# A change to a kernel

A Trainium2 kernel in raw Bass. Each change is traced through the code before it is run; then its result is given, and at the end why.

## The inputs

From the reference program:

~~~python
D_MODEL = 1024
BATCH = 1
SEQ = 256
DEPTH = 2
CHUNK = 64
N_MIXERS = 2
POOL_WINDOWS = (2, 4, 8, 16)
N_POOL_GROUPS = len(POOL_WINDOWS)
POOL_GROUP_DIM = D_MODEL // N_POOL_GROUPS
HEAD_DIM = 64
N_HEADS = D_MODEL // HEAD_DIM
Q_BLOCK = 128
D_FF_DENSE = ((8 * D_MODEL // 3 + 127) // 128) * 128
N_EXPERTS = 8
TOP_K = 2
D_FF_EXPERT = 7 * D_MODEL // 2
RMS_EPS = 1e-6
N_POOL_LAYERS = (DEPTH + 1) // 2
N_ATTN_LAYERS = DEPTH // 2
N_DENSE_LAYERS = (DEPTH + 1) // 2
N_MOE_LAYERS = DEPTH // 2
NEG_INF = -1e30
kernel_name = "hybrid_pool_fox_moe_trunk"
_drawn_inputs = setup_inputs
def setup_inputs(seed: int = 0) -> dict:
    key = jax.random.key(seed)
    ks = jax.random.split(key, 16)
    D, H = D_MODEL, N_HEADS
    def nrm(k, shape, fan_in):
        return jax.random.normal(k, shape, jnp.float32) * (fan_in ** -0.5)
    x = jax.random.normal(ks[0], (BATCH, SEQ, D), jnp.float32)
    norm_g = 1.0 + 0.05 * jax.random.normal(ks[1], (DEPTH, 4, D), jnp.float32)
    pool_w = nrm(ks[2], (N_POOL_LAYERS, N_POOL_GROUPS, POOL_GROUP_DIM, POOL_GROUP_DIM), POOL_GROUP_DIM)
    pool_scale = 1.0 + 0.1 * jax.random.normal(ks[3], (N_POOL_LAYERS, D), jnp.float32)
    attn_w_in = nrm(ks[4], (N_ATTN_LAYERS, D, 3 * D + H), D)
    attn_b_f = 3.0 + 0.5 * jax.random.normal(ks[5], (N_ATTN_LAYERS, H), jnp.float32)
    attn_w_out = nrm(ks[6], (N_ATTN_LAYERS, D, D), D)
    ffn_w_gate = nrm(ks[7], (N_DENSE_LAYERS, D, D_FF_DENSE), D)
    ffn_w_up = nrm(ks[8], (N_DENSE_LAYERS, D, D_FF_DENSE), D)
    ffn_w_down = nrm(ks[9], (N_DENSE_LAYERS, D_FF_DENSE, D), D_FF_DENSE)
    moe_w_router = nrm(ks[10], (N_MOE_LAYERS, D, N_EXPERTS), D)
    moe_w_gate = nrm(ks[11], (N_MOE_LAYERS, N_EXPERTS, D, D_FF_EXPERT), D)
    moe_w_up = nrm(ks[12], (N_MOE_LAYERS, N_EXPERTS, D, D_FF_EXPERT), D)
    moe_w_down = nrm(ks[13], (N_MOE_LAYERS, N_EXPERTS, D_FF_EXPERT, D), D_FF_EXPERT)
    return {"x": x, "norm_g": norm_g, "pool_w": pool_w, "pool_scale": pool_scale,
            "attn_w_in": attn_w_in, "attn_b_f": attn_b_f, "attn_w_out": attn_w_out,
            "ffn_w_gate": ffn_w_gate, "ffn_w_up": ffn_w_up, "ffn_w_down": ffn_w_down,
            "moe_w_router": moe_w_router, "moe_w_gate": moe_w_gate,
            "moe_w_up": moe_w_up, "moe_w_down": moe_w_down}
def setup_inputs(seed=0):
    import zlib
    import numpy as np
    out = dict(_drawn_inputs(seed))
    spreads = {}
    factors = {}
    for name, (base, spread) in spreads.items():
        noise = np.random.default_rng([zlib.crc32(name.encode()), seed]).standard_normal(out[name].shape)
        drawn = base * np.exp(spread * noise) if base else spread * noise
        out[name] = __import__('jax').numpy.asarray(drawn.astype(out[name].dtype))
    for name, factor in factors.items():
        out[name] = (out[name] * factor).astype(out[name].dtype)
    return out
~~~

## The kernel

This version passes the check below. Parts that the changes do not touch are left out, as marked.

~~~python
from contextlib import ExitStack, nullcontext
import numpy as np
import concourse.bass as bass
from concourse import mybir
P = 128
D = 1024
KB = D // P
T = 256
TB = T // P
HALF = 512
POOL_WINDOWS = (2, 4, 8, 16)
POOL_G = len(POOL_WINDOWS)
H = 16
HD = D // H
# ... lines 15 to 20 left out
E = 8
# ... lines 22 to 25 left out
UNIT = 2048
RAW_SLOTS = 10
EXTRA_SLOTS = 5
# ... lines 29 to 31 left out
QK_U0 = V_U0 + 4
# ... lines 33 to 35 left out
PAIRS = E // 2
# ... lines 37 to 45 left out
LAST_YG = 10
# ... lines 47 to 60 left out
    for tb in range(TB):
        for i, to in enumerate((sel, sel2)):
# ... lines 63 to 65 left out
    for tb in range(TB):
# ... lines 67 to 74 left out
    for tb in range(TB):
# ... lines 76 to 83 left out
def is_pair(p, n):
    return isinstance(p, int) and p == n
# ... lines 86 to 89 left out
def trunk(nc, x_d, norm_g, pool_w, pool_scale, w_in, b_f, w_out, ffn_gate, ffn_up, ffn_down,
# ... lines 91 to 98 left out
    with ExitStack() as ctx:
        def sb(name, shape, dt=f32):
            return ctx.enter_context(nc.sbuf_tensor(name, shape, dt))
        def sem(name):
            return ctx.enter_context(nc.semaphore(name))
        with nc.sbuf_tensor("order", [P, 8], f32) as order, nc.sbuf_tensor("order_i", [P, 8], u32) as order_i:
            pass
# ... lines 106 to 108 left out
        root_t = sb("root_t", [P, 8, TB])
        rstd = sb("rstd", [P, 8, TB])
        gain_t6 = sb("gain_t6", [P, KB])
        bf = sb("bf", [H, 1])
        with nc.sbuf_tensor("raw_lo", [P, RAW_SLOTS, UNIT], f32r) as raw_lo:
            pass
        raw = sb("raw", [P, RAW_SLOTS, UNIT])
        w_hi = sb("w_hi", [P, SPLIT_SLOTS, UNIT], f32r)
        x = sb("x", [P, TB, D])
        xn = sb("xn", [P, TB, D])
# ... lines 119 to 124 stand in the diff
            pass
        with nc.sbuf_tensor("raw_h_lo", [P, UNIT], f32r) as raw_h_lo:
            pass
        with nc.sbuf_tensor("pool_y", [P, TB, D], f32) as pool_y:
            pass
        h_lo = sb("h_lo", [P, KB, T], f32r)
        with nc.sbuf_tensor("o_hi", [P, KB, T], f32r) as o_hi:
            pass
        y = sb("y", [P, TB, D])
        with nc.sbuf_tensor("gain", [P, 2, D], f32) as gain:
            pass
        h_b = sb("h_b", [P, KB, CAP_B])
        aT_b = sb("aT_b", [P, HALF])
        gain_last = sb("gain_last", [P, D])
# ... lines 139 to 141 left out
        with nc.sbuf_tensor("aT_b2", [P, HALF], f32) as aT_b2:
            pass
        aT_hi = sb("aT_hi", [P, HALF], f32r)
        aT_lo = sb("aT_lo", [P, HALF], f32r)
        with nc.sbuf_tensor("small_w", [P, KB, H + E], f32) as small_w:
            pass
# ... lines 148 to 152 left out
        with nc.sbuf_tensor("bands", [P, POOL_G, 3 * P], f32) as bands, \
                nc.sbuf_tensor("scale", [P, D], f32) as scale:
            pass
        with ExitStack() as attn:
            def sa(name, shape, dt=f32):
                return attn.enter_context(nc.sbuf_tensor(name, shape, dt))
            with nc.sbuf_tensor("w_hi_q", [P, UNIT], f32r) as w_hi_q:
                pass
            qk = sa("qk", [P, 2 * T])
# ... lines 162 to 172 left out
            with nc.sbuf_tensor("w_hi_h", [P, UNIT], f32r) as w_hi_h:
                pass
            head_row = sa("head_row", [LO_ROW + H, H, P], f32r)
            with nc.sbuf_tensor("silu_w", [P, HALF], f32) as silu_w, nc.sbuf_tensor("act_w", [P, HALF], f32) as act_w, \
                    nc.sbuf_tensor("aT_hi_w", [P, HALF], f32r) as aT_hi_w, \
                    nc.sbuf_tensor("aT_lo_w", [P, HALF], f32r) as aT_lo_w:
                pass
            with nc.sbuf_tensor("h_whole", [P, KB, T], f32) as h_whole:
                pass
            o_lo = sa("o_lo", [P, KB, T], f32r)
            with nc.sbuf_tensor("norm_rows", [KB, P], f32) as norm_rows, nc.sbuf_tensor("ident8", [KB, KB], f32) as ident8:
                pass
            with nc.sbuf_tensor("w_hi_v", [P, UNIT], f32r) as w_hi_v:
# ... lines 186 to 213 left out
        with nc.sbuf_tensor("raw_extra_lo", [P, EXTRA_SLOTS - 1, UNIT], f32r) as raw_extra_lo:
            pass
        raw_extra = sb("raw_extra", [P, EXTRA_SLOTS - 1, UNIT])
        bank = [ctx.enter_context(nc.psum_tensor(f"bank{i}", [P, HALF], f32)) for i in range(8)]
# ... lines 218 to 223 left out
        def last_out(tb, half):
            return bank[(3, 5, 6, 7)[2 * tb + half]][:, :]
# ... lines 226 to 228 left out
        unit_used = sem("unit_used")
# ... lines 230 to 253 left out
        sqrt_done = sem("sqrt_done")
        gain_in = [sem("gain_in0"), sem("gain_in1")]
        out_in = sem("out_in")
        sq_done = sem("sq_done")
# ... lines 258 to 264 left out
        yg_done = sem("yg_done")
        x_done = sem("x_done")
# ... lines 267 to 271 left out
        small_hi = sem("small_hi")
        small_lo = sem("small_lo")
        f_psum = sem("f_psum")
        fz_done = sem("fz_done")
        fe_done = sem("fe_done")
# ... lines 277 to 282 stand in the diff
        mx_done = sem("mx_done")
        exp_done = sem("exp_done")
        p_done = sem("p_done")
        pT_psum = sem("pT_psum")
# ... lines 287 to 306 left out
        he_hi_done = sem("he_hi_done")
        he_lo_done = sem("he_lo_done")
        ye_act = sem("ye_act")
        ye_dve = sem("ye_dve")
# ... lines 311 to 316 stand in the diff
        landed, on_slot = [], [0] * RAW_SLOTS
        for u in range(MOE_U0):
            on_slot[u % RAW_SLOTS] += 32 if QK_U0 <= u < OUT_U0 else 16
            landed.append(on_slot[u % RAW_SLOTS])
# ... lines 321 to 394 left out
        def sq_at(n, tb):
            if n == 0:
                return tb + 1
            if n == 7:
                return 20 + 2 * tb + 2
            before, pre = 2 + 6 * ((n - 1) // 2), n % 2 == 0
            if n < 3 or n > 4:
                return before + (4 + tb + 1 if pre else 2 * tb + 2)
            return before + 3 * tb + (3 if pre else 2)
# ... lines 404 to 414 left out
            return tb_of(b) + 1 if phase == 1 else 2 + 4 * (phase - 2) + b + 1
        def tb_of(b):
            return b // 2
        def input_bank(phase, b):
# ... lines 419 to 424 stand in the diff
            def rows(w, first, blocks, col, n):
                return w[first * P:(first + blocks) * P, col:col + n].rearrange("(b p) n -> p b n", p=P)
            def row_pairs(w, first):
                return w[first * P:(first + 2) * P, :].rearrange("(p b) n -> p (b n)", b=2)[:, None, :]
            def load(u, src, n):
                if u >= RAW_SLOTS:
                    sp.wait_ge(unit_used, u - RAW_SLOTS + 1)
                sp.dma_start(part(raw, u % RAW_SLOTS, n), src).then_inc(raw_in[u % RAW_SLOTS], 16)
            for tb in range(TB):
                sp.dma_start(x[:, tb, :], x_d[0, tb * P:(tb + 1) * P, :]).then_inc(x_in[tb], 16)
            sp.dma_start(bands[:, :, :], bands_d).then_inc(bands_in, 16)
            load(0, pool_w[0].rearrange("g (b p) n -> p (g b) n", p=P), FG)
            sp.dma_start(scale[:, :], pool_scale.to_broadcast([P, D])).then_inc(scale_in, 16)
            sp.dma_start(gain[:, 1, :], norm_g[0, 1:2, :].to_broadcast([P, D])).then_inc(pool_gain_in, 16)
            sp.dma_start(consts[:, :], consts_d).then_inc(consts_in, 16)
            sp.dma_start(gain_t[:, :], norm_g[0, 2, :].rearrange("(k p) -> p k", p=P),
# ... lines 441 to 443 left out
            sp.dma_start(small_w[:, :, 0:H],
                         w_in[0, :, 3 * D:3 * D + H].rearrange("(k p) n -> p k n", p=P)).then_inc(small_in, 16)
# ... lines 446 to 449 left out
            sp.dma_start(bf[:, :], b_f.rearrange("o h -> h o")).then_inc(small_in, 16)
# ... lines 451 to 461 left out
            for j in range(H // 2):
                u = QK_U0 + j
                sp.wait_ge(unit_used, u - RAW_SLOTS + 1)
                for i in range(2):
                    sp.dma_start(part(raw, u % RAW_SLOTS, T)[:, :, i * P:(i + 1) * P],
                                 rows(w_in[0], 0, KB, i * D + j * P, P)).then_inc(raw_in[u % RAW_SLOTS], 16)
# ... lines 468 to 471 left out
            def raw_free(p, j):
                pair, at = divmod(j, PAIR_UNITS)
                if at < ROUND_UNITS:
                    sp.wait_ge(unit_used, p * ROUND_UNITS + (pair * ROUND_UNITS + MOE_U0 + at + 1))
                else:
                    sp.wait_ge(b_used, p * (2 * ROUND_UNITS) + (pair * 2 * ROUND_UNITS + used_b(0, at)))
            def load_e(p, j, src, n):
# ... lines 479 to 481 left out
                elif EXPERT_RING[j] < RAW_SLOTS:
                    sp.wait_ge(unit_used, MOE_U0 - RAW_SLOTS + EXPERT_RING[j] + 1)
                else:
                    sp.wait_ge(*[(unit_used, OUT_U0), (unit_used, OUT_U0 + 1), (unit_used, MOE_U0), (x_done, 6),
                                 (x_done, 6)][EXPERT_RING[j] - RAW_SLOTS])
                sp.dma_start(blocks_of(raw_slot(s), n), src).then_inc(raw_in[s], 16)
            def expert_a(p, e, ahead=0):
                at = ahead * 2 * ROUND_UNITS
                gate_e, up_e, down_e = matrix(moe_gate, e), matrix(moe_up, e), matrix(moe_down, e)
                for s in range(-1, N_BG):
# ... lines 492 to 501 left out
                    if s >= 0 and halves_a(s) == 2:
                        for u in range(2):
                            load_e(p, at + j_down(s, 1) + u, row_pairs(down_e, KB * s + 4 + 2 * u), UNIT)
            def expert_b(p, e):
                gate_e, up_e, down_e = matrix(moe_gate, e), matrix(moe_up, e), matrix(moe_down, e)
                for s in range(-1, N_BG):
                    if s < N_BG - 1:
                        n, blocks = b_cols(s + 1), KB // units_b(s + 1)
                        for u in range(units_b(s + 1)):
                            load_e(p, j_gate_b(s + 1) + u, rows(gate_e, blocks * u, blocks, (s + 1) * D, n), n)
                        for u in range(units_b(s + 1)):
                            load_e(p, j_up_b(s + 1) + u, rows(up_e, blocks * u, blocks, (s + 1) * D, n), n)
                    if s >= 0:
                        for u in range(units_b(s)):
                            load_e(p, j_down_b(s) + u, row_pairs(down_e, KB * s + 2 * u), UNIT)
            def of_table(at):
                return sp.value_load(rtab_i[0:1, bass.ds(at, 1)], min_val=0, max_val=E - 1)
            expert_a(0, 0)
            sp.wait_ge(rtab_done, 1)
            pairs = sp.value_load(rtab_i[0:1, 0:1], min_val=PAIRS, max_val=PAIRS + X_PAIRS)
            with sp.Fori(0, pairs) as p:
# ... lines 523 to 534 stand in the diff
                sc.wait_ge(raw_in[source], arrived)
                if used is not None:
                    sc.wait_ge(unit_used, used)
                nc.scalar.activation(to, raw_slot(source), ACT.Copy).then_inc(hi_ready, 1)
            def hi(u):
                split_hi(hi_slot(u), slot_of(u), landed[u], hi_free(u))
            def squares(n, tb):
                if n:
                    sc.wait_ge(x_done, n - 2 + tb + 1)
                if n == 6 and tb == 1:
                    sc.wait_ge(x_front, 1)
                    sc.wait_ge(sq_done, sq_at(6, 0))
                nc.scalar.activation(ye[:, :] if n == 6 else xn[:, tb, :], x[:, tb, :], ACT.Square,
                                     accum_out=sums[:, n, tb, 0:1]).then_inc(sq_done, 1)
            def post_squares(n, tb, source, ready, squared, after=None):
                sc.wait_ge(*ready)
                for half in range(2):
                    if half == 1 and after is not None:
                        sc.wait_ge(yg_done, after)
                    nc.scalar.activation(squared(tb, half), source(tb, half), ACT.Square,
                                         accum_out=sums[:, n, tb, half:half + 1]).then_inc(sq_done, 1)
            def in_xn(tb, half):
                return xn[:, tb, half * HALF:(half + 1) * HALF]
# ... lines 558 to 561 left out
            def input_hi(phase, blocks=range(TB)):
                for b in [2 * tb + i for tb in blocks for i in range(2)]:
                    sc.wait_ge(tr_done, 4 * phase + b + 1)
                    nc.scalar.activation(input_part(h_hi, phase, b), bank_blocks(phase, b),
                                         ACT.Copy).then_inc(h_hi_done, 1)
            def gained(k, columns, tb):
                return nc.scalar.activation(h_whole[:, k, tb * P:(tb + 1) * P], columns, ACT.Copy, scale=gain_t[:, k:k + 1])
            def pooled_squares(tb):
                for half in range(2):
                    sc.wait_ge(y_done, 2 * tb + half + 1)
                    nc.scalar.activation(in_v(tb, half), in_y(tb, half), ACT.Square,
                                         accum_out=sums[:, 1, tb, half:half + 1]).then_inc(sq_done, 1)
            def dense_hi(tb):
# ... lines 575 to 578 left out
                nc.scalar.activation(h_hi[:, :, tok], h_whole[:, :, tok], ACT.Copy).then_inc(h_hi_done, 1)
# ... lines 580 to 586 left out
            for half in range(2):
                cols = slice(half * HALF, (half + 1) * HALF)
                nc.scalar.activation(xn[:, 0, cols], x[:, 0, cols], ACT.Copy, scale=rstd[:, 0, 0:1]).then_inc(xn_half, 1)
# ... lines 590 to 593 left out
            for b in (2, 3):
                sc.wait_ge(tr_done, b + 1)
                for i in range(4):
                    k = 4 * (b - 2) + i
                    step = nc.scalar.activation(h_whole[:, k, P:T], bank[b][:, i * P:(i + 1) * P], ACT.Copy,
                                                scale=gain_t0[:, k:k + 1])
# ... lines 600 to 621 left out
            def silu_dense(s, tb):
# ... lines 623 to 631 left out
                else:
                    nc.scalar.activation(silu_d[tb][:, :], bank[tb][:, :], ACT.Silu,
                                         scale=rstd[:, 2, tb:tb + 1]).then_inc(silu_done, 1)
            def aT_high(to, q):
                sc.wait_ge(aT_psum, q)
                nc.scalar.activation(to[:, :], bank[2][:, :], ACT.Copy).then_inc(aT_hi_done, 1)
            def aT_high_dense(s, tb):
# ... lines 639 to 642 left out
                elif s > 0:
                    sc.wait_ge(unit_used, u_down(s - 1) + units_f(s - 1))
                nc.scalar.activation(aT_dense(s, tb)[0][:, :], bank[2 + tb][:, :], ACT.Copy).then_inc(aT_hi_done, 1)
# ... lines 646 to 677 left out
            nc.scalar.activation(fe[:, :], fe[:, :], ACT.Exp, scale=-1.0).then_inc(fe_done, 1)
            sc.wait_ge(fe_done, 1)
            nc.scalar.activation(fl[:, :], fe[:, :], ACT.Ln, bias=1.0).then_inc(fl_done, 1)
            for half in range(2):
                sc.wait_ge(unit_used, V_U0 + half + 3)
                for tb in range(TB):
                    nc.scalar.activation(v[:, tb, half * HALF:(half + 1) * HALF], bank[4 + 2 * tb + half][:, :],
                                         ACT.Copy).then_inc(v_done, 1)
                if half == 0:
                    hi(QK_U0 + 1)
            def pT_copy(j):
                for i in range(2):
                    sc.wait_ge(pT_psum, 2 * j + i + 1)
                    if j > 0:
                        sc.wait_ge(o_psum, j)
                    nc.scalar.activation(pT[:, i, :], bank[4 + i][:, 0:3 * P], ACT.Copy).then_inc(pT_done, 1)
            def out_hi(j):
                sc.wait_ge(o_psum, j + 1)
# ... lines 696 to 705 stand in the diff
                for i in range(2):
                    for b in range(TB):
                        sc.wait_ge(mx_done, 2 * j + i + 1)
                        nc.scalar.activation(logit[:, i, b * P:(2 * b + 1) * P], logit[:, i, b * P:(2 * b + 1) * P],
                                             ACT.Exp, bias=nmx[:, j, 2 * i + b:2 * i + b + 1],
                                             accum_out=den[:, j, 2 * i + b:2 * i + b + 1]).then_inc(exp_done, 1)
            hi(OUT_U0 + 2)
            pT_copy(H // 2 - 1)
            out_hi(H // 2 - 1)
            hi(OUT_U0 + 3)
            def attn_out(tb, half):
                return bank[(3, 7, 1, 2)[2 * tb + half]][:, :]
            hi(MOE_U0)
            sc.wait_ge(eps_done, 1)
            nc.scalar.activation(root_t[:, 6, 1:2], root_t[:, 7, 0:1], ACT.Sqrt).then_inc(sqrt_done, 1)
            post_squares(5, 0, attn_out, (y0_psum, 3), in_xn, after=7)
            for half in range(2):
                sc.wait_ge(*((out_half, 1), (unit_used, MOE_U0))[half])
                nc.scalar.activation(in_xn(1, half), attn_out(1, half), ACT.Square,
                                     accum_out=sums[:, 5, 1, half:half + 1]).then_inc(sq_done, 1)
                if half == 0:
                    sc.wait_ge(sq_done, sq_at(5, 1) - 1)
# ... lines 728 to 730 left out
            sc.wait_ge(sq_done, sq_at(5, 1))
            nc.scalar.activation(root_t[:, 5, 0:1], sums[:, 5, 1, 1:2], ACT.Sqrt, scale=1.0 / D,
                                 bias=root_t[:, 6, 0:1]).then_inc(sqrt_done, 1)
            def residual_copied(tb):
                for b in (2 * tb, 2 * tb + 1):
                    sc.wait_ge(tr_done, 4 * 3 + b + 1)
                    nc.scalar.activation(input_part(x_t, 3, b), bank_blocks(3, b), ACT.Copy).then_inc(x_t_done, 1)
# ... lines 738 to 740 left out
            sc.wait_ge(sq_done, sq_at(6, 1))
            sc.wait_ge(x_done, 6)
            nc.scalar.activation(root_t[:, 5, :], sums[:, 6, :, 0], ACT.Sqrt, scale=1.0 / D,
                                 bias=root_t[:, 7, 0:1]).then_inc(sqrt_done, 1)
            for j in range(1, 3):
                hi(MOE_U0 + j)
            def he_hi(p, ahead=0):
                for i in range(2):
                    sc.wait_ge(he_psum, p * 3 + (3 * ahead + i + 1))
                    nc.scalar.activation(h_e[:, 0, 4 * i:4 * i + 4, :], bank_blocks(3, 6 + i),
                                         ACT.Copy).then_inc(he_hi_done, 1)
# ... lines 752 to 757 left out
            def pair(p):
# ... lines 759 to 769 left out
                def silu_halves(s):
                    for h in range(halves_a(s)):
                        sc.wait_ge(unit_used, used(last_gate(s)))
                        sc.wait_ge(act_done, q0 + (2 * s - 1 + h if s else 0))
                        nc.scalar.activation(silu_a[h][:, :], bank[gate_bank[h]][:, :], ACT.Silu).then_inc(silu_done, 1)
                def aT_high_a(s, h):
                    if h == 1:
                        sc.wait_ge(unit_used, used(j_down(s, 0) + 1))
                    elif s > 0:
                        sc.wait_ge(unit_used, used(j_down(s - 1, 1) + 1))
# ... lines 780 to 782 left out
                for s in range(N_BG):
                    hi_to(min(before_transpose(s) + 2, ROUND_UNITS - 1))
                    aT_high_a(s, 0)
                    if s == 1:
                        sc.wait_ge(gT_psum, p * 2 + 1)
                        nc.scalar.activation(gselT[:, :], bank[3][:, 0:T], ACT.Copy).then_inc(gT_done, 1)
# ... lines 789 to 794 left out
                nc.scalar.activation(h_b[:, :, :], bank[6][:, :].rearrange("p (k c) -> p k c", c=CAP_B),
                                     ACT.Copy).then_inc(h_b_done, 1)
                sc.wait_ge(unit_used, used(ROUND_UNITS - 1))
                nc.scalar.activation(ye[:, 0:HALF], bank[4][:, :], ACT.Copy).then_inc(ye_act, 1)
                for s in range(N_BG):
# ... lines 800 to 803 left out
                    if s == 0:
                        sc.wait_ge(gT_psum, p * 2 + 2)
                        nc.scalar.activation(gselT[:, :], bank[3][:, 0:T], ACT.Copy).then_inc(gT_done, 1)
                if is_pair(p, PAIRS - 1):
                    sc.wait_ge(pairs_done, 1)
                    pairs[0] = pair_count(sc, rtab_i)
                with pair_follows(sc, p, pairs):
# ... lines 811 to 816 stand in the diff
                    hi_e(ROUND_UNITS + 2)
                    hi_e(ROUND_UNITS + 3)
            for p in range(PAIRS):
                pair(p)
# ... lines 821 to 837 stand in the diff
            def link(ins):
                steps[0] += 1
                ins.then_inc(dve, 1)
                ve.wait_ge(dve, steps[0])
# ... lines 842 to 845 left out
            def lo(u):
                split_lo(hi_slot(u), slot_of(u), u + 1 - WHOLE_UNITS)
            def lo_half(u, half):
                cols = slice(half * (UNIT // 2), (half + 1) * (UNIT // 2))
# ... lines 850 to 854 left out
            def root(n, first, blocks=1):
                m, m4, r, t, p = (root_t[:, i, first:first + blocks] for i in range(5))
                total = sums[:, n, first:first + blocks, 0]
                ve.wait_ge(sq_done, sq_at(n, first + blocks - 1))
# ... lines 859 to 874 left out
                last = nc.vector.scalar_tensor_tensor(rstd[:, n, first:first + blocks], p, -15.0 / 16, r,
# ... lines 876 to 882 left out
            def quick_root(n, first, blocks, sqrt_at, mean=False):
                m, half_m, r, t, s = (root_t[:, i, first * (blocks > 1):first * (blocks > 1) + blocks] for i in (0, 1, 2, 3, 5))
                total = sums[:, n, first:first + blocks, 0]
                ve.wait_ge(sq_done, sq_at(n, first + blocks - 1))
                if n % 2:
                    link(nc.vector.tensor_tensor(total, total, sums[:, n, first:first + blocks, 1], ALU.add))
                if mean:
                    nc.vector.tensor_scalar(m, total, 1.0 / D, EPS, ALU.mult, ALU.add).then_inc(mean_done, 1)
                link(nc.vector.tensor_scalar(half_m, total, -0.5 / D, -0.5 * EPS, ALU.mult, ALU.add))
                ve.wait_ge(sqrt_done, sqrt_at)
# ... lines 893 to 899 left out
            def gain_landed(n):
                ve.wait_ge(gain_in[n % 2], 16 * (n // 2 - (1 if n % 2 == 0 else 0)))
            def norm_x(n, tb):
                gain_landed(n)
                nc.vector.scalar_tensor_tensor(xn[:, tb, :], x[:, tb, :], rstd[:, n, tb:tb + 1],
                                               gain[:, n % 2, :], ALU.mult, ALU.mult).then_inc(xn_done, 1)
            def add_normed(n, tb, scaled):
                nc.vector.scalar_tensor_tensor(x[:, tb, :], scaled[:, tb, :], rstd[:, n, tb:tb + 1], x[:, tb, :],
                                               ALU.mult, ALU.add).then_inc(x_done, 1)
# ... lines 909 to 923 left out
            yg = [0]
# ... lines 925 to 1061 left out
            link(nc.vector.tensor_scalar(fz[:, :], bank[1][0:H, 0:T], bf[:, 0:1], None, ALU.add))
            nc.vector.scalar_tensor_tensor(fe[:, :], fz[:, :], -1.0, fz[:, :], ALU.mult, ALU.max).then_inc(fz_done, 1)
            link(nc.vector.tensor_scalar(fz[:, :], fz[:, :], -1.0, 0.0, ALU.mult, ALU.max))
            lo(QK_U0)
# ... lines 1066 to 1074 left out
                                    ALU.subtract).then_inc(ncT_done, 1)
            lo(QK_U0 + 1)
            def out_lo(j):
                ve.wait_ge(o_hi_done, j + 1)
# ... lines 1079 to 1088 stand in the diff
                    if j > 0:
                        ve.wait_ge(pT_psum, 2 * (j - 1) + i + 1)
                    for b in range(TB):
                        step = nc.vector.tensor_tensor_reduce(
                            out=logit[:, i, b * P:(2 * b + 1) * P], in0=bank[1 + i][:, b * P:(2 * b + 1) * P],
                            in1=consts[:, C_MASK + b * P:C_MASK + (2 * b + 1) * P], scale=1.0, scalar=NEG_INF,
# ... lines 1095 to 1127 left out
            def scaled_half(half):
                cols = slice(half * HALF, (half + 1) * HALF)
                ve.wait_ge(sq_done, sq_at(5, 1) - 1 + half)
                nc.vector.tensor_tensor(v[:, 1, cols], attn_out(1, half), gain[:, 1, cols],
                                        ALU.mult).then_inc(yg_done, 1)
                yg[0] += 1
            def added_half(half):
                cols = slice(half * HALF, (half + 1) * HALF)
                scaled_ready()
                nc.vector.scalar_tensor_tensor(x[:, 1, cols], v[:, 1, cols], rstd[:, 5, 1:2], x[:, 1, cols], ALU.mult,
                                               ALU.add).then_inc((x_front, x_done)[half], 1)
# ... lines 1139 to 1150 left out
            nc.vector.tensor_tensor(xn[:, 1, :], x[:, 1, :], gain[:, 0, :], ALU.mult).then_inc(xn_done, 1)
            nc.vector.tensor_tensor(xn[:, 0, HALF:D], x[:, 0, HALF:D], gain[:, 0, HALF:D], ALU.mult).then_inc(xn_done, 1)
# ... lines 1153 to 1218 left out
            def pair(p):
# ... lines 1220 to 1237 left out
                def gated_halves(s):
                    for h in range(halves_a(s)):
                        ve.wait_ge(silu_done, q0 + (2 * s + h + 1))
                        ve.wait_ge(unit_used, used(last_up(s)))
# ... lines 1242 to 1262 left out
                ve.wait_ge(unit_used, used(ROUND_UNITS - 1))
                nc.vector.tensor_copy(ye[:, HALF:D], bank[5][:, :]).then_inc(ye_dve, 1)
# ... lines 1265 to 1276 left out
                if is_pair(p, PAIRS - 1):
# ... lines 1278 to 1287 left out
            for p in range(PAIRS):
                pair(p)
            with ve.If(pairs[0] > PAIRS):
                with ve.Fori(PAIRS, pairs[0]) as p:
# ... lines 1292 to 1313 stand in the diff
            def three(out, a_hi, a_lo, b_hi, b_lo, first, last):
                mm(out, a_hi, b_hi, start=first, stop=False)
                mm(out, a_hi, b_lo, start=False, stop=False)
                return mm(out, a_lo, b_hi, start=False, stop=last)
            def keep_warm(n, source=ident, to=bank[0]):
                for _ in range(n):
                    mm(to[:, 0:P], source, source, start=True, stop=True)
# ... lines 1321 to 1323 left out
            def input_transposed(phase, tb):
                if phase > 1:
                    pe.wait_ge(xn_done, 2 * (phase - 2) + tb + 1)
                source = x if phase == 1 else xn
                for i in range(2):
                    if phase == 1:
                        pe.wait_ge((x_half, x_done)[i], tb + 1)
# ... lines 1331 to 1348 left out
            mm(bank[7][:, 0:KB], norm_rows[:, :], ident8[:, :], start=True, stop=True).then_inc(row_psum, 1)
# ... lines 1350 to 1357 left out
            def pool_mixed(tb, groups):
                tok = slice(tb * P, (tb + 1) * P)
                for g in groups:
# ... lines 1361 to 1366 left out
                    if g % 2 == 1:
                        step.then_inc((pool_psum, (y0_psum, unit_used)[tb])[g // 2], 1)
# ... lines 1369 to 1403 left out
            def ffn_wide(u, i, banks, free):
                hi, lo = weights(u + i, HALF)
# ... lines 1406 to 1423 left out
            def ffn_down(s, i, blocks, between=None):
                hi, lo = weights(u_down(s) + i, D)
# ... lines 1426 to 1467 left out
            def v_unit(i, blocks=range(TB)):
                hi, lo = weights(V_U0 + i, HALF)
# ... lines 1470 to 1475 left out
                if TB - 1 in blocks:
                    step.then_inc(unit_used, 1)
# ... lines 1478 to 1507 left out
            def head_outputs(j):
                if j > 0:
                    pe.wait_ge(o_lo_done, j)
                for i in range(2):
                    pe.wait_ge(pT_done, 2 * j + i + 1)
                    c = (2 * j + i) * HD
                    to = bank[6][i * HD:(i + 1) * HD, :]
                    mm(to[:, 0:T], v[:, 0, c:c + HD], pT[:, i, 0:T], start=True, stop=False)
                    step = mm(to[:, P:T], v[:, 1, c:c + HD], pT[:, i, T:3 * P], start=False, stop=True)
                step.then_inc(o_psum, 1)
            for j in range(H // 2):
                hi, lo = weights(QK_U0 + j, T)
# ... lines 1520 to 1527 stand in the diff
                if j > 0:
                    pe.wait_ge(mx_done, 2 * (j - 1) + 2)
                else:
                    pe.wait_ge(ncT_done, 1)
                    pe.wait_ge(heads_in, 16)
                for b in range(TB):
                    for i in range(2):
                        mm(logits(i, b), head_row[:, 2 * j + i, :], ncT2[:, 0:(b + 1) * P], start=b == 0, stop=False)
                if j > 0:
                    heads_transposed(j - 1)
                pe.wait_ge(q_done, j + 1)
                pe.wait_ge(k_done, j + 1)
                for b in range(TB):
                    for i in range(2):
                        h0 = i * HD
                        step = mm(logits(i, b), qk[h0:h0 + HD, b * P:(b + 1) * P], qk[h0:h0 + HD, T:T + (b + 1) * P],
                                  start=False, stop=b == TB - 1)
                        if b == TB - 1:
                            step.then_inc(s_psum, 1)
                if j > 0:
                    head_outputs(j - 1)
            def out_part(w, tb):
                hi, lo = weights(OUT_U0 + w, D)
# ... lines 1551 to 1561 left out
                if tb == 1:
                    step.then_inc(unit_used, 1)
# ... lines 1564 to 1576 left out
            def residual_transposed(tb):
                for i in range(2):
                    if tb == 1:
                        keep_warm(WARM[2 + 2 * i])
                    pe.wait_ge(*((x_done, 5), (x_done, 5), (x_front, 1), (x_done, 6))[2 * tb + i])
# ... lines 1582 to 1623 left out
            def expert_in(p, j, s, banks, units, tokens=None):
                n = b_cols(s)
                for u in units:
                    if tokens is not None and u in (0, 2):
                        pe.wait_ge(he_lo_done, tokens + u // 2)
                    hi, lo = weights_e(p, j + u, n)
# ... lines 1630 to 1640 left out
            def pair(p):
# ... lines 1642 to 1683 left out
                def down_a(s, h):
                    pe.wait_ge(aT_lo_done, q0 + (2 * s + h + 1))
                    for i in range(2):
                        hi, lo = weights_e(p, j_down(s, h) + i, D)
# ... lines 1688 to 1786 left out
        def _(po):
            free = {3: (x_done, 2), 4: (x_done, 2), 5: (x_done, 4), 6: (xn_done, 2), 7: (he_lo_done, 2)}
            for n in range(3, 8):
                po.wait_ge(*free[n])
                po.dma_start(gain[:, n % 2, :],
                             norm_g[n // 4, n % 4:n % 4 + 1, :].to_broadcast([P, D])).then_inc(gain_in[n % 2], 16)
                if n == 6:
                    po.wait_ge(gain_in[0], 32)
                    po.wait_ge(x_done, 5)
                    nc.gpsimd.tensor_tensor(xn[:, 0, 0:HALF], x[:, 0, 0:HALF], gain[:, 0, 0:HALF],
                                            ALU.mult).then_inc(xn_done, 1)
                if n == 4:
                    po.wait_ge(unit_used, V_U0 + 2)
                    po.dma_start(head_row[:, :, :], heads_d.bitcast(f32r)).then_inc(heads_in, 16)
# ... lines 1801 to 1804 left out
            po.wait_ge(pairs_done, 1)
            nc.gpsimd.tensor_tensor(more, incl, big, ALU.subtract).then_inc(pool_step, 1)
            po.wait_ge(pool_step, 1)
# ... lines 1808 to 1810 left out
            po.wait_ge(pool_step, 3)
            nc.gpsimd.tensor_tensor(shift, shift, most, ALU.subtract).then_inc(pool_step, 1)
            po.wait_ge(rank_copied, 2)
            nc.gpsimd.tensor_tensor(over[:, :, :], rank[:, :, :], cap[:, None, :].to_broadcast([P, TB, E]),
                                    ALU.subtract).then_inc(pool_step, 1)
            po.wait_ge(pool_step, 5)
# ... lines 1817 to 1819 left out
            po.wait_ge(pool_step, 7)
            nc.gpsimd.tensor_tensor(over[:, :, :], over[:, :, :], shift[:, None, :].to_broadcast([P, TB, E]),
                                    ALU.mult).then_inc(pool_step, 1)
            po.wait_ge(pool_step, 8)
            nc.gpsimd.tensor_tensor(rank[:, :, :], rank[:, :, :], over[:, :, :], ALU.add).then_inc(pool_step, 1)
            po.wait_ge(pool_step, 9)
            nc.gpsimd.tensor_tensor(prod[:, :, :, :], m12[:, :, :, :],
                                    rank[:, :, None, :].to_broadcast([P, TB, 2, E]), ALU.mult).then_inc(pool_step, 1)
            po.wait_ge(pool_step, 10)
            nc.gpsimd.tensor_tensor(prod[:, :, :, 0:4], prod[:, :, :, 0:4], prod[:, :, :, 4:8],
                                    ALU.add).then_inc(pool_step, 1)
            po.wait_ge(pool_step, 11)
            nc.gpsimd.tensor_tensor(prod[:, :, :, 0:2], prod[:, :, :, 0:2], prod[:, :, :, 2:4],
                                    ALU.add).then_inc(pool_step, 1)
            po.wait_ge(pool_step, 12)
            nc.gpsimd.tensor_tensor(gpos[:, :, :], prod[:, :, :, 0], prod[:, :, :, 1], ALU.add).then_inc(pool_step, 1)
            po.wait_ge(pool_step, TABLE_STEPS)
# ... lines 1837 to 1840 left out
            po.wait_ge(pool_step, TABLE_STEPS + 4)
            po.wait_ge(gates_done, 1)
            for tb in range(TB):
                for i, to in enumerate((gsel, sel2)):
                    nc.gpsimd.tensor_tensor(to[:, tb, :], to[:, tb, :], gate[:, tb, i:i + 1].to_broadcast([P, P]),
                                            ALU.mult).then_inc(pool_step, 1)
            po.wait_ge(pool_step, TABLE_STEPS + 8)
            nc.gpsimd.tensor_tensor(gsel[:, :, :], gsel[:, :, :], sel2[:, :, :], ALU.add).then_inc(pool_step, 1)
            nc.gpsimd.tensor_scalar(gpos[:, :, :], gpos[:, :, :], float(-P), None, ALU.add).then_inc(sel_done, 1)
            po.wait_ge(pool_step, FIRST_STEPS)
            po.wait_ge(rtab_done, 1)
            pairs = po.value_load(rtab_i[0:1, 0:1], min_val=PAIRS, max_val=PAIRS + X_PAIRS)
            factor = rstd[:, 6, :, None].to_broadcast([P, TB, P])
            with po.Fori(0, pairs) as p:
                po.wait_ge(gT_psum, p * 2 + 1)
                po.wait_ge(sel_done, p * 2 + 1)
                select(po, nc.gpsimd, pool_step, p * (2 * SELECT_STEPS) + FIRST_STEPS, gpos, gpos_next, slots_step[:, 0, :, :], gate,
                       factor, sel, sel2, gsel, iota_b[:, :], sel_ready, sel_done, ALU)
                po.wait_ge(gT_psum, p * 2 + 2)
# ... lines 1860 to 1865 stand in the diff
    s, t = np.arange(P)[:, None], np.arange(P)[None, :]
    c = np.zeros((P, C_ALL), np.float32)
    c[:, C_IDENT:C_IDENT + P] = s == t
    c[:, C_ONES:C_ONES + P] = 1
# ... lines 1870 to 1874 left out
    tok = np.arange(T)
    bands = np.zeros((P, POOL_G, 3 * P), np.float32)
    for g, w in enumerate(POOL_WINDOWS):
        full = ((tok[:, None] <= tok[None, :]) & (tok[:, None] > tok[None, :] - w)) / np.minimum(tok + 1, w)[None, :]
        full = full - np.eye(T)
        bands[:, g, 0:T] = full[0:P]
        bands[:, g, T:] = full[P:, P:]
# ... lines 1882 to 1897 left out
~~~

## The check

Each version is built for the chip and then run in the instruction-level simulator with its race detector on. The run must end, and the outputs must be finite and agree with the reference within bounds. A version can fail by a data race, a semaphore race, a deadlock, NaN or inf, wrong values, a read of memory that it has not written, or a refusal by the build. The simulator fills memory that was never written with NaN and refuses most reads of bytes that still belong to an earlier tile.

## Change 1, to the kernel above

~~~diff
--- before.py
+++ after.py
@@ -119,6 +119,8 @@
         with nc.sbuf_tensor("x_t", [P, KB, T], f32) as x_t:
             pass
         with nc.sbuf_tensor("h_e", [P, 2, KB, P], f32r) as h_e:
+            pass
+        with nc.sbuf_tensor("h_both", [P, 2, KB, T], f32r) as h_both:
             pass
         h_hi = sb("h_hi", [P, KB, T], f32r)
         with nc.sbuf_tensor("raw_h", [P, UNIT], f32) as raw_h:
@@ -277,6 +279,9 @@
         fl_done = sem("fl_done")
         ncT_done = sem("ncT_done")
         v_done = sem("v_done")
+        q_psum = sem("q_psum")
+        q_part = sem("q_part")
+        k_part = sem("k_part")
         q_done = sem("q_done")
         k_done = sem("k_done")
         s_psum = sem("s_psum")
@@ -311,6 +316,8 @@
         sc_psum = sem("sc_psum")
         acc_done = sem("acc_done")
         last_psum = sem("last_psum")
+        last_copied = sem("last_copied")
+        last_scaled = sem("last_scaled")
         down_half = sem("down_half")
         sel_ready = sem("sel_ready")
         pool_step = sem("pool_step")
@@ -419,6 +426,8 @@
             return (3, 7, 1, 2)[b] if phase == 3 and b < 4 else b
         def bank_blocks(phase, b):
             return bank[input_bank(phase, b)][:, :].rearrange("p (b n) -> p b n", n=T if phase == 0 else P)
+        out_parts = [(0, slice(0, HALF // 2)), (0, slice(HALF // 2, HALF)), (0, slice(HALF, D)),
+                     (1, slice(0, HALF)), (1, slice(HALF, D))]
         block = ctx.enter_context(nc.Block())
         @block.sync
         def _(sp):
@@ -523,12 +532,10 @@
                 expert_b(p, of_table(p + (1 + PAIRS + X_PAIRS)))
                 with sp.If(p < pairs - 1):
                     expert_a(p, of_table(p + 2), 1)
-            for tb in range(TB):
-                for half in range(2):
-                    cols = slice(half * HALF, (half + 1) * HALF)
-                    sp.wait_ge(x_done, 2 * 3 + 2 * tb + half + 1)
-                    sp.dma_start(out_d[0, tb * P:(tb + 1) * P, cols], x[:, tb, cols]).then_inc(out_in, 16)
-            sp.wait_ge(out_in, 16 * 2 * TB)
+            for n, (tb, cols) in enumerate(out_parts):
+                sp.wait_ge(x_done, 2 * 3 + n + 1)
+                sp.dma_start(out_d[0, tb * P:(tb + 1) * P, cols], x[:, tb, cols]).then_inc(out_in, 16)
+            sp.wait_ge(out_in, 16 * len(out_parts))
         @block.scalar
         def _(sc):
             def split_hi(to, source, arrived, used):
@@ -696,10 +703,12 @@
                 nc.scalar.activation(o_hi[:, j, :], bank[6][:, 0:T], ACT.Copy).then_inc(o_hi_done, 1)
             for j in range(H // 2):
                 hi(QK_U0 + j + 2)
-                sc.wait_ge(unit_used, QK_U0 + j + 1)
+                sc.wait_ge(q_psum, j + 1)
                 if j > 0:
                     sc.wait_ge(s_psum, 2 * j)
-                nc.scalar.activation(qk[:, 0:T], bank[0][:, 0:T], ACT.Copy, scale=HD ** -0.5).then_inc(q_done, 1)
+                nc.scalar.activation(qk[:, 0:T], bank[0][:, T:2 * T], ACT.Copy, scale=HD ** -0.5).then_inc(q_part, 1)
+                sc.wait_ge(unit_used, QK_U0 + j + 1)
+                nc.scalar.activation(qk[:, T:2 * T], bank[3][:, T:2 * T], ACT.Copy).then_inc(k_part, 1)
                 if j > 0:
                     pT_copy(j - 1)
                     out_hi(j - 1)
@@ -811,6 +820,9 @@
                     hi_e(ROUND_UNITS)
                     he_hi(p, 1)
                     hi_e(ROUND_UNITS + 1)
+                if is_pair(p, PAIRS - 1):
+                    sc.wait_ge(sqrt_done, 3)
+                    nc.scalar.activation(root_t[:, 6, 1:2], root_t[:, 7, 0:1], ACT.Sqrt).then_inc(sqrt_done, 1)
                 sc.wait_ge(b_used, used_b(p, 2 * ROUND_UNITS - 1))
                 nc.scalar.activation(ye[:, 0:HALF], bank[4][:, :], ACT.Copy).then_inc(ye_act, 1)
                 with pair_follows(sc, p, pairs):
@@ -821,17 +833,14 @@
             with sc.If(pairs[0] > PAIRS):
                 with sc.Fori(PAIRS, pairs[0]) as p:
                     pair(p)
-            sc.wait_ge(sqrt_done, 3)
-            nc.scalar.activation(root_t[:, 6, 1:2], root_t[:, 7, 0:1], ACT.Sqrt).then_inc(sqrt_done, 1)
             for tb in range(TB):
                 for half in range(2):
                     sc.wait_ge(last_psum, 2 * tb + half + 1)
-                    if half == 1:
-                        sc.wait_ge(yg_done, LAST_YG + 2 * tb + 1)
                     nc.scalar.activation(in_y(tb, half), last_out(tb, half), ACT.Square,
                                          accum_out=sums[:, 7, tb, half:half + 1]).then_inc(sq_done, 1)
             sc.wait_ge(mean_done, 2)
             nc.scalar.activation(root_t[:, 5, :], root_t[:, 0, :], ACT.Sqrt).then_inc(sqrt_done, 1)
+            nc.scalar.activation(in_xn(1, 1), last_out(1, 1), ACT.Copy).then_inc(last_copied, 1)
         @block.vector
         def _(ve):
             steps = [0]
@@ -1079,10 +1088,11 @@
                 nc.vector.tensor_tensor(o_lo[:, j, :], bank[6][:, 0:T], o_hi[:, j, :].bitcast(f32),
                                         ALU.subtract).then_inc(o_lo_done, 1)
             for j in range(H // 2):
-                ve.wait_ge(unit_used, QK_U0 + j + 1)
-                if j > 0:
-                    ve.wait_ge(s_psum, 2 * j)
-                nc.vector.tensor_copy(qk[:, T:2 * T], bank[3][:, 0:T]).then_inc(k_done, 1)
+                ve.wait_ge(q_part, j + 1)
+                nc.vector.scalar_tensor_tensor(qk[:, 0:T], bank[0][:, 0:T], HD ** -0.5, qk[:, 0:T], ALU.mult,
+                                               ALU.add).then_inc(q_done, 1)
+                ve.wait_ge(k_part, j + 1)
+                nc.vector.tensor_tensor(qk[:, T:2 * T], bank[3][:, 0:T], qk[:, T:2 * T], ALU.add).then_inc(k_done, 1)
                 lo(QK_U0 + j + 2)
                 for i in range(2):
                     ve.wait_ge(s_psum, 2 * j + i + 1)
@@ -1292,22 +1302,19 @@
                     pair(p)
             assert yg[0] == LAST_YG
             gain_landed(7)
-            for tb in range(TB):
-                for half in (1, 0):
-                    cols = slice(half * HALF, (half + 1) * HALF)
-                    ve.wait_ge(last_psum, 2 * tb + half + 1)
-                    if half == 0:
-                        ve.wait_ge(sq_done, sq_at(7, tb) - 1)
-                    nc.vector.tensor_tensor(xn[:, tb, cols], last_out(tb, half), gain[:, 1, cols],
-                                            ALU.mult).then_inc(yg_done, 1)
-            yg[0] += 4
+            for tb, half in ((0, 0), (0, 1), (1, 0)):
+                cols = slice(half * HALF, (half + 1) * HALF)
+                ve.wait_ge(sq_done, sq_at(7, tb) - 1 + half)
+                nc.vector.tensor_tensor(xn[:, tb, cols], last_out(tb, half), gain[:, 1, cols],
+                                        ALU.mult).then_inc(yg_done, 1)
+            yg[0] += 3
             quick_root(7, 0, TB, 5, True)
             scaled_ready()
-            for tb in range(TB):
-                for half in range(2):
-                    cols = slice(half * HALF, (half + 1) * HALF)
-                    nc.vector.scalar_tensor_tensor(x[:, tb, cols], xn[:, tb, cols], rstd[:, 7, tb:tb + 1],
-                                                   x[:, tb, cols], ALU.mult, ALU.add).then_inc(x_done, 1)
+            for n, (tb, cols) in enumerate(out_parts):
+                if n == len(out_parts) - 1:
+                    ve.wait_ge(last_scaled, 1)
+                nc.vector.scalar_tensor_tensor(x[:, tb, cols], xn[:, tb, cols], rstd[:, 7, tb:tb + 1],
+                                               x[:, tb, cols], ALU.mult, ALU.add).then_inc(x_done, 1)
         @block.tensor
         def _(pe):
             mm = nc.tensor.matmul
@@ -1520,8 +1527,10 @@
                 for i in range(2):
                     for k in range(KB):
                         cols = slice(i * P, (i + 1) * P)
-                        step = three(bank[3 * i][:, 0:T], hi[:, k, cols], lo[:, k, cols],
-                                     h_hi[:, k, :], h_lo[:, k, :], k == 0, k == KB - 1)
+                        mm(bank[3 * i][:, :], hi[:, k, cols], h_both[:, :, k, :], start=k == 0, stop=False)
+                        step = mm(bank[3 * i][:, 0:T], lo[:, k, cols], h_hi[:, k, :], start=False, stop=k == KB - 1)
+                    if i == 0:
+                        step.then_inc(q_psum, 1)
                 step.then_inc(unit_used, 1)
                 def logits(i, b):
                     return bank[1 + i][:, b * P:b * P + (b + 1) * P]
@@ -1860,6 +1869,10 @@
                 po.wait_ge(sel_done, p * 2 + 2)
                 assert select(po, nc.gpsimd, pool_step, p * (2 * SELECT_STEPS) + (FIRST_STEPS + SELECT_STEPS), gpos, gpos_next,
                               slots_step[:, 1, :, :], gate, factor, sel, sel2, gsel, iota_a, sel_ready, sel_done, ALU) == SELECT_STEPS
+            po.wait_ge(gain_in[1], 16 * 3)
+            po.wait_ge(last_copied, 1)
+            nc.gpsimd.tensor_tensor(xn[:, 1, HALF:D], xn[:, 1, HALF:D], gain[:, 1, HALF:D],
+                                    ALU.mult).then_inc(last_scaled, 1)
 _INS = ["x", "norm_g", "pool_w", "pool_scale", "attn_w_in", "attn_b_f", "attn_w_out", "ffn_w_gate", "ffn_w_up",
         "ffn_w_down", "moe_w_router", "moe_w_gate", "moe_w_up", "moe_w_down"]
 def _constants():
~~~

### Trace

1. Hunks in order.
- SBUF: `h_both` [P,2,KB,T] f32r is opened and closed just before `h_hi`.
- Semaphores `q_psum`, `q_part`, `k_part`, `last_copied`, `last_scaled`.
- `out_parts`: five output pieces; the SP output loop waits x_done 7..11, and out_in 80.
- ACT heads: qk[:,0:T] from bank 0 columns T:2T (q_part), and qk[:,T:2T] from bank 3 columns T:2T (k_part).
- ACT pair: the dummy Sqrt moves into pair PAIRS-1.
- ACT tail: the yg_done waits go, and a Copy of bank 7 into xn[1, HALF:D] is added.
- DVE heads: adds columns 0:T of banks 0 and 3 into qk.
- DVE tail: three gain multiplies, five x updates.
- PE heads: one 512-column matmul plus one 256-column matmul per k, and q_psum.
- Pool tail: in-place multiply on xn[1, HALF:D].

2. Does `h_both` cover `h_hi` and `h_lo` exactly? `h_hi` takes 8*256*4 = 8192 B at the address where `h_both` began. `raw_h`, `raw_h_lo` and `pool_y` are each closed before `h_lo = sb(...)`, so `h_lo` starts 8192 B later. `h_both` is 16384 B, and its index 0 is h_hi, index 1 h_lo. Both were the moving operands of the removed `three`, so both are written by then. `o_hi` opens after `h_lo` and lies over `y`, not over these bytes.

3. Matmul legality and arithmetic. The moving operand `h_both[:, :, k, :]` is 2 x 256 = 512 elements per partition with partitions in dim 0; the output `bank[3*i][:, :]` is 512 fp32, one 2 KiB bank. That is the limit the Trainium skill's PSUM page gives. The output is 2-D and the operand 3-D with equal counts; the builder's comparison of them is not printed. At k=0, start clears the bank and overwrites 512 columns. The second matmul adds lo*h_hi in 0:T. For k=7, columns 0:T hold hi*h_hi + lo*h_hi, and T:2T hold hi*h_lo. Their sum is the three-product result. The last write to T:2T carries stop=False, but last_mm has no effect on hardware by the same page, and the logits already put stop only on the b=1 region.

4. Head loop, j=0. PE finishes bank 0 and increments q_psum to 1, then fills bank 3 and increments unit_used to QK_U0+1. ACT passes `sc.wait_ge(q_psum, j + 1)` and reads bank 0 while PE writes bank 3, a different bank. ACT then waits unit_used before reading bank 3. DVE waits q_part 1, reads bank 0 and updates qk[:,0:T]; ACT may be in bank 3 then, with no shared bank. DVE waits k_part 1 before bank 3. Neither bank has two readers at once.

5. j=1, the reuse. Could PE overwrite bank 0 before DVE has read it? PE passed `pe.wait_ge(q_done, j + 1)` and `pe.wait_ge(k_done, j + 1)` with j=0 before its logits. q_done 1 follows both bank 0 reads, and k_done 1 follows both bank 3 reads. Could qk be rewritten under the logits of j=0? DVE lost its s_psum wait, but ACT waits s_psum 2 before its q write, and its k write follows on that path. DVE writes only after q_part and k_part, so it inherits that order. At j=7 ACT waits s_psum 14, the total from j=0..6, and the same pattern holds.

6. Operands of the new DVE instructions: each has one PSUM input and one SBUF input, so the limit of one PSUM tensor is kept. Query scaling: ACT scales the T:2T part by HD**-0.5 and DVE scales the 0:T part before adding. Keys have no scale on either part.

7. Does the removed DVE unit_used wait expose `lo(QK_U0 + j + 2)`? DVE first waits k_part j+1, which ACT raises after unit_used QK_U0+j+1, so the ordering survives. Cycle check: ACT raises q_part and k_part before `pT_copy(j - 1)`, as q_done was; PE needs them, through DVE's q_done and k_done, plus the preceding iteration's softmax. No circular wait appears. After the loop, attn_out uses bank 3 and PE has already waited k_done 8.

8. Dummy Sqrt in pair 3. `is_pair` demands an int, so it is emitted once, outside the dynamic loops. Printed increments before it make sqrt_done 3; it makes 4, and the tail makes 5, which `quick_root(7, 0, TB, 5, True)` needs. If more pairs follow, later Silu calls may switch tables again, which affects time alone.

9. Tail bank access. sq_at(7,0)=22 and sq_at(7,1)=24. DVE waits 21, 22, 23 for banks 3, 5, 6, each after ACT's square of that same bank. Those squares waited last_psum 1, 2, 3. Bank 7 is read by ACT alone, square then Copy. The removed yg_done waits kept ACT out of a bank DVE was reading; with the order reversed, the sq_done waits do that job.

10. xn. DVE writes [0,:] and [1,0:HALF]; ACT writes [1,HALF:D]. ACT had waited last_psum 4 and mean_done 2, so it comes after PE's expert work and DVE's earlier work. Pool waits `last_copied` 1, then multiplies in place, all in SBUF. Its gain wait is 48: gain_in[1] gets 16 each for n=3, 5, 7. Is gain row 1 intact? It is the row the removed DVE multiply read too; by byte offset, row 1 starts 4096 B into `gain`. CAP_B's line is left out, but `h_b` is filled from a 512-column bank, so it is 2048 B; `aT_b` adds 2048 B, and row 1 is `gain_last`.

11. DVE end: yg becomes 13 after three increments. `scaled_ready` is not printed; its count appears to follow yg[0]. The fifth x update waits last_scaled 1. Chain: DVE squares wait, mean_done, ACT Sqrt to 5, ACT Copy, Pool, DVE piece 4. DVE's root needs only the Sqrt, so the chain has no cycle.

12. Outputs: x_done was 6, and pieces raise it to 7..11; SP waits 6+n+1 with the same list. The pieces cover 256+256+512 columns for tb 0 and 512+512 for tb 1. Five DMAs give 80.

13. Weighing. No fault was found. The riskiest access is the 512-column matmul through `h_both` into banks 0 and 3; its reuse is closed by PE's q_done and k_done waits, its addresses by the allocation order. Residual doubt lies in the builder's treatment of the 3-D moving operand and in the hidden use of those banks. The forecast is a pass.

Verdict before the run: it passes the check (chance of passing: 87 in 100).

### Result

The version read memory that it had not written, or went out of bounds.

~~~text
RuntimeError: Attempt to read data for sbuf tensor h_both (id: 22) accessed memory that's potentially conflicting with
  - h_hi (line 101, 
~~~

## Trying a fix

The message says that a read through `h_both` touches bytes conflicting with `h_hi`, the tensor made in `sb`; the list is cut after that name. The simulator ties bytes to the tensor that wrote them. `nc.scalar.activation(h_hi[:, :, tok], ...)` shows them written as `h_hi`, and the upper half is likely written as `h_lo`. Change 1 reads both halves as `h_both` in `mm(bank[3 * i][:, :], hi[:, k, cols], h_both[:, :, k, :], ...)`. Step 2 matched the addresses, which is not enough. For most reads in this simulator, writes and reads must share one tensor, so here `h_both` becomes the live one, with `h_hi` and `h_lo` as its views. That mends hidden writers too. `raw_h`, `raw_h_lo` and `pool_y` must stay over the upper 8192 bytes, so an 8192-byte holder stands below them until they close.

~~~diff
--- before.py
+++ after.py
@@ -121,14 +121,14 @@
         with nc.sbuf_tensor("h_e", [P, 2, KB, P], f32r) as h_e:
             pass
-        with nc.sbuf_tensor("h_both", [P, 2, KB, T], f32r) as h_both:
-            pass
-        h_hi = sb("h_hi", [P, KB, T], f32r)
-        with nc.sbuf_tensor("raw_h", [P, UNIT], f32) as raw_h:
-            pass
-        with nc.sbuf_tensor("raw_h_lo", [P, UNIT], f32r) as raw_h_lo:
-            pass
-        with nc.sbuf_tensor("pool_y", [P, TB, D], f32) as pool_y:
-            pass
-        h_lo = sb("h_lo", [P, KB, T], f32r)
+        with nc.sbuf_tensor("h_hi_room", [P, KB, T], f32r):
+            with nc.sbuf_tensor("raw_h", [P, UNIT], f32) as raw_h:
+                pass
+            with nc.sbuf_tensor("raw_h_lo", [P, UNIT], f32r) as raw_h_lo:
+                pass
+            with nc.sbuf_tensor("pool_y", [P, TB, D], f32) as pool_y:
+                pass
+        h_both = sb("h_both", [P, 2, KB, T], f32r)
+        h_hi = h_both[:, 0, :, :]
+        h_lo = h_both[:, 1, :, :]
         with nc.sbuf_tensor("o_hi", [P, KB, T], f32r) as o_hi:
             pass
~~~

Every write through `h_hi` or `h_lo` now belongs to `h_both`, so the wide matmul reads its own tensor. Space and addresses stay: 8192 + 8192 B, with `raw_h`, `raw_h_lo` and `pool_y` over the upper half. Half-overwritten overlays are already in use, since `gain` row 1 is read after `h_b` is written. The risk is a left-out line that needs `h_hi` or `h_lo` as a tensor rather than a view, or a later fault that this one hid. A pass is likelier. Chance of passing: 80 in 100.

The patched version passed the check.

The run confirms that the check accepts `h_hi` and `h_lo` as views of a live `h_both`, 3-D moving operand included; the patched version was not run on a chip. If the sizes pack without gaps, the addresses, instructions and waits are those of the failing version, so the patch only quiets the check by giving the bytes one owner. It adds no order and gives up no part of the change. The lines that write `h_lo` are left out, so that they write it under that name is inferred and not read from the code.

## Why change 1 failed

The deciding rule comes from the check's text: most reads that use a name while the bytes still belong to another tensor are refused. Before the change, the three products read `h_hi[:, k, :]` and `h_lo[:, k, :]`, each under its own tensor's name, which protected those reads.

By the allocation arithmetic a chip would read the intended bytes in the failing version too, assuming the allocator packs these sizes without gaps; only the checker objects (not run on a chip).

The trace in hindsight. Step 2 went wrong. It asked "Does `h_both` cover `h_hi` and `h_lo` exactly?", got the addresses right, and closed with "so both are written by then". It took a write under `h_hi` or `h_lo` as valid for a read under `h_both`. In the printed code `h_both` occurs only in its declaration, followed by `pass`, and in the matmul read, with no writer.

Step 13 named the access through `h_both` as the riskiest, but closed it with "its addresses by the allocation order". Address equality does not answer the ownership question.

Steps 4 to 12 name no second fault, and the run of the patched version shows none. Their printed counts hold: `sqrt_done` 3, 4, 5, `x_done` 7 to 11 and `out_in` 80.

To carry over. When a change adds a closed `with nc.sbuf_tensor(...)` name as an overlay on later tensors, see that the bytes it reads were last written under that same name, or make the names views of one live tensor; matching addresses are not enough for this simulator.
